# A change to a kernel

A Trainium2 kernel in raw Bass. Each change is traced through the code before it is run; then its result is given, and at the end why.

## The inputs

From the reference program:

~~~python
D_MODEL = 1024
BATCH = 1
SEQ = 512
DEPTH = 2
CHUNK = 64
N_A_LAYERS = DEPTH // 2
N_B_LAYERS = DEPTH - N_A_LAYERS
GMLP_BLOCK = 128
GMLP_WIDTH = D_MODEL
GMLP_GROUPS = 8
GMLP_GROUP_DIM = GMLP_WIDTH // GMLP_GROUPS
ATTN_HEADS = 16
HEAD_DIM = D_MODEL // ATTN_HEADS
LEFT_CHUNKS = 8
BAND_CHUNKS = LEFT_CHUNKS + 1
BAND = BAND_CHUNKS * CHUNK
REL_CLIP = 256
FFN_HIDDEN = 4 * D_MODEL
RMS_EPS = 1e-6
LN_EPS = 1e-5
NEG_INF = -1e30
DEPTH_2 = 1
Q_BLOCK = 128
ROPE_THETA = 10000.0
EPS = 1e-6
GN_EPS = 1e-5
NEG_BIG = -1e30
A_HEADS = 8
A_HEAD_DIM = 64
IDX_HEADS = 8
IDX_DIM = 64
TOPK_MAX = 256
A_WIDTH = A_HEADS * A_HEAD_DIM
R_HEADS = 4
R_QK_DIM = 128
R_V_DIM = 256
R_WIDTH = R_HEADS * R_V_DIM
D_FF = 2816
PLE_DIM = 256
IN_WIDTH = sum(IN_SPLITS)
_drawn_inputs = setup_inputs
def setup_inputs(seed=0):
    out = dict(first_inputs(seed))
    for name, value in second_inputs(seed + 1).items():
        if name != "x":
            out[name + "_2"] = value
    return out
def setup_inputs(seed=0):
    import zlib
    import numpy as np
    out = dict(_drawn_inputs(seed))
    spreads = {}
    factors = {'a_ln_b': 6.324,
     'ffn1_norm_2': 8.0,
     'mix_norm_2': 4.918,
     'ret_gn_2': 8.0,
     'ffn2_norm_2': 8.0,
     'ple_norm_2': 64.0,
     'p_2': 3.166,
     'w_ple_gate_2': 4.689,
     'w_ple_proj_2': 3.167}
    for name, (base, spread) in spreads.items():
        noise = np.random.default_rng([zlib.crc32(name.encode()), seed]).standard_normal(out[name].shape)
        drawn = base * np.exp(spread * noise) if base else spread * noise
        out[name] = __import__('jax').numpy.asarray(drawn.astype(out[name].dtype))
    for name, factor in factors.items():
        out[name] = (out[name] * factor).astype(out[name].dtype)
    return out
~~~

## The kernel

This version passes the check below. Parts that the changes do not touch are left out, as marked.

~~~python
from contextlib import ExitStack, contextmanager
import concourse.bass as bass
from concourse import mybir
F32 = mybir.dt.float32
F32R = mybir.dt.float32r
I32 = mybir.dt.int32
ALU = mybir.AluOpType
ACT = mybir.ActivationFunctionType
AX = mybir.AxisListType.X
P = 128
SEQ = 512
D = 1024
DT = D // P
TT = SEQ // P
SLOTS = 4
UNIT = DT * P
CH = 64
HD = 64
FFN_A = 4096 // P
FFN_B = 2816 // P
NEG = -1e30
TAKEN = -3e38
TWO_PI = 6.283185307179586
TWO_PI_1 = 6.28125
TWO_PI_2 = 507.0 / 2 ** 18
TWO_PI_3 = TWO_PI - TWO_PI_1 - TWO_PI_2
PI_DOWN = 3.1415925
ROUND = 12582912.0
(G_MIX0, G_MIX0_OUT, G_FFN0, G_FFN0_OUT, G_MIX1, G_MIX1_OUT, G_FFN1, G_FFN1_OUT, G_KV,
 G_B_FFN1, G_B_MIX, G_B_FFN2, G_B_PLE, G_B_FINAL, G_RET) = range(15)
C_EPS6, C_EPS5, C_INV64, C_SIGN64, C_INV128, C_SIGN128 = range(6)
def groups_of(tiles):
    return [min(DT, tiles - g) for g in range(0, tiles, DT)]
PRODUCTS = (("gmlp_v", 8), ("gmlp_u", 8), ("gmlp_out", 8), ("ffn_a0", 2 * FFN_A),
            ("att_v", 8), ("att_kq", 16), ("att_out", 8), ("ffn_a1", 2 * FFN_A),
            ("ffn_b1", 2 * FFN_B + 8 * len(groups_of(FFN_B))), ("mix_heads", 11), ("ret_qk", 8), ("ret_v", 8),
            ("ret_gate", 8), ("merge_a", 8), ("merge", 24), ("mix_out", 8), ("ffn_b2", 2 * FFN_B + 8 * len(groups_of(FFN_B))),
            ("ple", 16))
FIRST = {name: sum(n for _, n in PRODUCTS[:k]) for k, (name, _) in enumerate(PRODUCTS)}
UNITS = sum(n for _, n in PRODUCTS)
def weight_plan():
    full = UNIT
    last = groups_of(FFN_B)[-1] * P
    wide_b = 2 * FFN_B + 8 * (len(groups_of(FFN_B)) - 1)
    plan = [((FIRST["ffn_b1"] + wide_b) // 4, [full] * 4), (2, [last] * 4),
            ((FIRST["merge"] - FIRST["mix_heads"]) // 4, [full] * 4), (1, [full] * 3),
            (2, [full, full // 2, full] * 4),
            ((8 + wide_b) // 4, [full] * 4), (2, [last] * 4),
            (4, [full, full // 4] * 2)]
    assert sum(n * len(c) for n, c in plan) == UNITS
# ... lines 51 to 57 stand in the diff
PAIRS = 4
def weight_slot(u):
    for first, end, zero in WIDE:
        if first <= u < end:
            return (u - zero) % (2 * SLOTS)
    out = FIRST["mix_out"]
    if u >= out:
        return u % SLOTS + SLOTS * ((u - out) // SLOTS % 2)
    return u % SLOTS
def slot_before(u):
    return next((v for v in range(u - 1, max(-1, u - 3 * SLOTS), -1) if weight_slot(v) == weight_slot(u)
                 and (weight_slot(u) < SLOTS or u - v == 2 * SLOTS)), None)
def bank_of(u):
    return 7 if u in SPARE else u % SLOTS
class Count:
    def __init__(self, sem, n=0):
        self.sem, self.n, self.terms = sem, n, []
    def now(self, back=0):
        value = self.n - back
        for i, per in self.terms:
            if per:
                value = i * per + value
        return value
    def next(self, k=1):
        self.n += k
        return self.now()
@contextmanager
def loop(eng, times, counts):
    counts = [(c, per) for c, per in counts if per]
    starts = [c.n for c, _ in counts]
    with eng.Fori(0, times) as i:
        for c, per in counts:
            c.terms.append((i, per))
        yield i
    for (c, per), start in zip(counts, starts):
        assert c.n - start == per, (c.sem, c.n - start, per)
        c.terms.pop()
        c.n = start + times * per
def program(nc, xT, weights, gains, cols, lng, lnb, bs, wsT, rel, pos, ident_d, decay, pT, out):
    with ExitStack() as ctx:
        def at(name, kb, shape, dt=F32):
            return nc.alloc_sbuf_tensor_at(name, shape, dt, offset=16512 + int(kb * 1024))
        H = at("H", 0, [P, DT, SEQ])
        M = at("M", 16, [P, DT, SEQ])
        VT = at("VT", 16, [P, TT, D])
        MGL = at("MGL", 80, [P, DT, SEQ], F32R)
        XH = at("XH", 32, [P, DT, SEQ], F32R)
        XL = at("XL", 48, [P, DT, SEQ], F32R)
        ANG = at("ANG", 196, [P, 2, SEQ])
        HH = at("HH", 64, [P, DT, SEQ], F32R)
        HL = at("HL", 80, [P, DT, SEQ], F32R)
        LNG = at("LNG", 64, [P, D])
        LNB = at("LNB", 68, [P, D])
        BS = at("BS", 72, [P, DT, P])
        WST = at("WST", 76, [P, DT, P])
        AQIQ = at("AQIQ", 64, [P, 8, SEQ])
        AK = at("AK", 80, [P, SEQ])
        IK = at("IK", 82, [P, SEQ])
        AVW = at("AVW", 84, [P, TT, P])
        SC = at("SC", 86, [P, 1280])
        MK = at("MK", 91, [P, 1280])
        GT = at("GT", 72, [P, 4, SEQ])
        DECAY = at("DECAY", 188, [P, 4, SEQ])
        YN = at("YN", 196, [P, TT, 256])
        RH = at("RH", 144, [P, DT, SEQ], F32R)
        RL = at("RL", 16, [P, TT, D], F32R)
        GA0 = at("GA0", 72, [P, 4, SEQ])
        GA1 = at("GA1", 176, [P, 4, SEQ])
        MT = at("MT", 188, [P, 4, SEQ])
        RAW = at("RAW", 96, [P, SLOTS, UNIT])
        WH = at("WH", 112, [P, SLOTS, UNIT], F32R)
        WL = at("WL", 128, [P, SLOTS, UNIT], F32R)
# ... lines 130 to 150 left out
        SS = at("SS", 184, [P, SEQ])
        RI = at("RI", 186, [P, SEQ])
        PROB = at("PROB", 188, [P, 2, 2, SEQ])
        PROBT = at("PROBT", 196, [P, 2, SEQ])
        NMX = at("NMX", 203.875, [P, 4])
        SUMX = at("SUMX", 203.90625, [P, 4])
        RECX = at("RECX", 203.9375, [P, 4])
        ROT = at("ROT", 188, [P, 4, SEQ])
        POS = at("POS", 200, [P, SEQ], I32)
        IDENT = at("IDENT", 202, [P, P])
        ONES = at("ONES", 202.5, [P, P])
        GAIN = at("GAIN", 203, [P, 15 * DT])
        COL = at("COL", 203.5, [P, 8])
        RT = at("RT", 203.5625, [P, 8])
        TOP = at("TOP", 203.8125, [P, 8])
        BN = at("BN", 204, [P, TT, 2, 6])
        MV = at("MV", 204.25, [P, TT, 2])
        SD = at("SD", 204.3125, [P, 4])
        RSD = at("RSD", 204.375, [P, 4])
        COS64, SIN64, COS128, SIN128 = (ROT[:, n, :] for n in range(4))
        PS = ctx.enter_context(nc.psum_tensor("PS", [P, 8, SEQ], F32))
        def sem(name):
            return ctx.enter_context(nc.semaphore(name))
        landed = [sem(f"weights_landed{n}") for n in range(SLOTS)]
        high_split = sem("weights_high_split")
        weights_split = sem("weights_split")
        units_done = sem("units_done")
        evacuated = sem("evacuated")
        pool_go, act_go, dve_go = sem("pool_go"), sem("act_go"), sem("dve_go")
        in_const, in_gmlp = sem("in_const"), sem("in_gmlp")
        in_x = [sem(f"in_x{t}") for t in range(DT)]
        in_pos, in_decay, in_p = sem("in_pos"), sem("in_decay"), sem("in_p")
        in_bias = [sem(f"in_bias{a}") for a in range(2)]
        out_written = sem("out_written")
        ones_set = sem("ones_set")
        x_ready = sem("x_parts_ready")
        h_ready = sem("hidden_parts_ready")
        residual = sem("residual_ready")
        sq_ready = sem("squares_ready")
        ss_ready = sem("square_sum_ready")
        xh_ready = sem("high_ready")
        stat_ready = sem("stat_ready")
        root_ready = sem("root_ready")
        ri_ready = sem("rinv_ready")
        spread_ready, ri_copied = sem("rinv_spread"), sem("rinv_copied")
        to_act, act_out = sem("to_act"), sem("act_out")
        dve_self, act_self = sem("dve_self"), sem("act_self")
        v_normed, gate_done, gate_read = sem("v_normed"), sem("gate_done"), sem("gate_read")
        s_done2, x_done, e_done = sem("pair_scores_done"), sem("pair_biased"), sem("pair_exp_done")
        p_done, t_done2, pt_done = sem("pair_probs_ready"), sem("pair_transposed"), sem("pair_probs_t_ready")
        pv_done2, o_high, o_low = sem("pair_values_done"), sem("pair_high_ready"), sem("pair_low_ready")
        avw_done, index_ready = sem("avw_transposed"), sem("index_inputs_ready")
        index_done, relu_done, index_added = sem("index_done"), sem("relu_done"), sem("index_added")
        turned, rotated = sem("rotation_cosine_done"), sem("rotated")
        scores_masked, work_copied = sem("index_scores_masked"), sem("top_work_copied")
        ret_s, ret_p = sem("ret_scores_done"), sem("ret_decayed")
        ret_y, ret_mv, ret_sd = sem("ret_y_done"), sem("ret_variance"), sem("ret_root")
        ret_n, ret_t = sem("ret_normed"), sem("ret_transposed")
        ret_g, ret_c = sem("ret_gate_ready"), sem("ret_gated")
        ret_high, ret_low = sem("ret_high_ready"), sem("ret_low_ready")
        sums_inverted, first_scaled = sem("sparse_sums_inverted"), sem("sparse_first_scaled")
        ya_high, ya_low = sem("sparse_high_ready"), sem("sparse_low_ready")
        ga_ready, gb_ready = sem("merge_gate_a_ready"), sem("merge_gate_b_ready")
        merged, mg_high, mg_low = sem("merged"), sem("merged_high_ready"), sem("merged_low_ready")
        def gain(g, t):
            return GAIN[:, g * DT + t:g * DT + t + 1]
        def col(c):
            return COL[:, c:c + 1]
        def merge_gate(f):
            return GA0[:, f, :] if f < 4 else GA1[:, f - 4, :]
        def swapped(n):
# ... lines 222 to 227 stand in the diff
            return P * (t + 1)
        def off(t):
            return P * (t * (t + 1) // 2)
        widths = unit_widths()
        def weights_of(u):
            k = weight_slot(u)
            if k < SLOTS:
                return WH[:, k, :], WL[:, k, :]
            high = WLA[:, k - SLOTS, :] if u < 24 else \
                WHB[:, k - SLOTS, :] if 116 <= u < 120 else WH2[:, k - SLOTS, :]
            low = WLB[:, k - SLOTS, :] if 116 <= u < 120 else WLX[k - SLOTS] if 124 <= u < 128 else                 WL2[:, k - SLOTS, :]
            return high, low
        def pool_splits(u):
            return u >= UNITS or any(first <= u < end for first, end in POOL_RANGES)
        block = ctx.enter_context(nc.Block())
        @block.sync
        def _(sp):
            split = Count(weights_split)
            u = column = 0
            for times, widths in weight_plan():
                per = sum(widths)
                def body(i):
                    c = column
                    for s, w in enumerate(widths):
                        slot = (u + s) % SLOTS
                        sp.wait_ge(weights_split, split.next())
                        src = weights[:, c:c + w] if i is None else weights[:, bass.ds(i * per + c, w)]
                        sp.dma_start(RAW[:, slot, 0:w], src).then_inc(landed[slot], 16)
                        c += w
                if times == 1:
                    body(None)
                else:
                    with loop(sp, times, [(split, len(widths))]) as i:
                        body(i)
                u += times * len(widths)
                column += times * per
            sp.wait_ge(out_written, 16 * DT)
        @block.gpsimd
        def _(pool):
            pool.sem_inc(weights_split, SLOTS)
            nc.gpsimd.memset(ONES[:], 1.0).then_inc(ones_set, 1)
            pool.wait_ge(ones_set, 1)
            def split_units(u, n, step=0):
                for v in range(u, u + n):
                    w = widths[v]
                    raw = RAW[:, v % SLOTS, 0:w]
                    high, low = weights_of(v)
                    pool.wait_ge(landed[v % SLOTS], 16 * (v // SLOTS + 1) + step * 16)
                    if v == FIRST["att_out"] + SLOTS:
                        pool.wait_ge(units_done, FIRST["att_out"] + SLOTS)
                    elif slot_before(v) is not None:
                        pool.wait_ge(units_done, slot_before(v) + 1 + SLOTS + step * SLOTS)
                    nc.gpsimd.tensor_tensor(high[:, 0:w], raw, ONES[:, 0:1].to_broadcast([P, w]),
                                            ALU.mult).then_inc(high_split, 1)
                    pool.wait_ge(high_split, v + 1 + step * SLOTS)
                    nc.gpsimd.tensor_tensor(low[:, 0:w], raw, high[:, 0:w].bitcast(F32),
                                            ALU.subtract).then_inc(weights_split, 1)
            for first, end in POOL_RANGES:
                if first:
                    pool.wait_ge(weights_split, SLOTS + first)
                u = first
                while u < end:
                    same = 1
                    while u + same * SLOTS + SLOTS <= end and \
                            widths[u + same * SLOTS:][:SLOTS] == widths[u:u + SLOTS] and \
                            all(weight_slot(u + v) == v % SLOTS == (u + v) % SLOTS and
                                slot_before(u + v) == u + v - SLOTS for v in range((same + 1) * SLOTS)):
                        same += 1
                    if same > 1:
                        with pool.Fori(0, same) as i:
                            split_units(u, SLOTS, i)
# ... lines 299 to 304 left out
        def _(pe):
            pe.sem_inc(units_done, SLOTS)
# ... lines 307 to 310 left out
            def product(tiles, xh, xl, ready=None, after=None):
# ... lines 312 to 317 left out
                for k in range(tiles):
                    if ready is not None:
# ... lines 320 to 322 left out
                    if k == tiles - 1:
                        last.then_inc(units_done, 1)
# ... lines 325 to 331 left out
            def together(*units, before_last=None, high=None):
                first = split.n - SLOTS
                deepest = max(tiles for tiles, *_ in units)
                for k in range(deepest):
                    if k == deepest - 1 and before_last:
                        before_last()
                    if high:
# ... lines 339 to 348 left out
                        for s, (tiles, xh, xl, ready) in enumerate(units):
                            last = nc.tensor.matmul(PS[:, (first + s) % SLOTS, :], weights_of(first + s)[0][:, w],
                                                    xl[:, k, :], start=False, stop=(k == tiles - 1))
                            if k == tiles - 1:
                                last.then_inc(units_done, 1)
                        continue
                    for s, (tiles, xh, xl, ready) in enumerate(units):
# ... lines 356 to 361 left out
                        if all(ready is not before for *_, before in units[:s]):
# ... lines 363 to 365 left out
                        if kk == tiles - 1:
                            last.then_inc(units_done, 1)
            def products(xh, xl, ready=None, before_last=None):
                if ready is not None:
# ... lines 370 to 376 left out
            def half_by_banks():
                first = split.n
                for q in range(4):
# ... lines 380 to 383 left out
                    for j in range(TT):
# ... lines 385 to 387 left out
                        for kk in range(2):
                            k = 2 * q + kk
                            w = slice(kk * SEQ, kk * SEQ + SEQ)
                            for x, wt in (XH, high), (XH, low), (XL, high):
                                last = nc.tensor.matmul(PS[:, (first + j) % SLOTS, :], x[:, k, tok], wt[:, w],
                                                        start=(k == 0 and x is XH and wt is high),
                                                        stop=(k == DT - 1 and x is XL))
                    last.then_inc(units_done, 1)
            def token_major_half(ready=None, before_last=None, high_now=None):
                first = split.n
                for q in range(4):
# ... lines 399 to 402 left out
                    for kk in range(2):
# ... lines 404 to 409 left out
                        for passes in ((XH, high), (XH, low)), ((XL, high),):
                            if ready is not None and passes[0][0] is XL:
                                pe.wait_ge(ready.sem, ready.now(back=DT - 1 - k))
                            for j in range(TT):
                                tok = slice(j * P, j * P + P)
                                for x, wt in passes:
                                    last = nc.tensor.matmul(PS[:, (first + j) % SLOTS, :], x[:, k, tok], wt[:, w],
                                                            start=(k == 0 and x is XH and wt is high),
                                                            stop=(k == DT - 1 and x is XL))
                    last.then_inc(units_done, 1)
            def products_token_major(ready=None, before_last=None, high_now=None):
                if ready is not None:
# ... lines 422 to 491 left out
            kq0 = FIRST["att_kq"]
            out0 = FIRST["att_out"]
            def kq_tile(j):
                n, k = kq0 + j // DT, j % DT
                xh, xl = (XH, XL) if n % 2 == 0 else (HH, HL)
                if k == 0:
                    pe.wait_ge(weights_split, n + 1 + SLOTS)
                    if n >= kq0 + 2:
                        pe.wait_ge(evacuated, n + 3)
                last = three_passes(kq_bank(n), n, slice(k * P, k * P + P), xh, xl, k, k == DT - 1)
                if k == DT - 1:
                    last.then_inc(units_done, 1)
# ... lines 504 to 514 left out
            def out_tile(j):
                n, k = (out0 + j % 2, j // 2) if j < 2 * DT - 2 else (out0 + 2, j - 2 * DT + 2)
                if k == 0:
                    pe.wait_ge(weights_split, n + 1 + SLOTS)
                    pe.wait_ge(evacuated, n + 1 if n != out0 + 1 else out0 + SLOTS)
                    if n == out0 + 2:
# ... lines 521 to 524 left out
            def filler(j):
                if j < 2 * DT * DT:
                    kq_tile(j)
                elif j < 2 * DT * DT + 3 * (DT - 1):
                    out_tile(j - 2 * DT * DT)
            def pair_scores(s):
                p, t = divmod(s, TT)
                if t == 0:
                    pe.wait_ge(evacuated, kq0 + 2 * p + 2 + SLOTS)
# ... lines 534 to 577 left out
            for n in range(out0, out0 + 3):
                out_high(n, DT - 1)
            pe.wait_ge(o_low, DT)
            for n in range(out0, out0 + 3):
                out_low(n, DT - 1).then_inc(units_done, 1)
            split.n, bank.n = out0 + 3 + SLOTS, out0 + 3
            for n in range(out0 + 3, out0 + DT):
# ... lines 585 to 589 left out
                last.then_inc(units_done, 1)
# ... lines 591 to 634 left out
            def two_bank_tile(u, k, evacuations):
# ... lines 636 to 639 left out
                if k == DT - 1:
                    last.then_inc(units_done, 1)
# ... lines 642 to 734 left out
            def branch_b_product():
# ... lines 736 to 745 left out
                last.then_inc(units_done, 1)
# ... lines 747 to 768 left out
        def _(act):
# ... lines 770 to 783 left out
            def split_high(u, turn=0):
                if pool_splits(u):
                    return
                if pool_splits(u - 1):
                    act.wait_ge(high_split, u)
                slot, w = u % SLOTS, widths[u]
                act.wait_ge(landed[slot], turn * 16 + 16 * (u // SLOTS + 1))
                S.activation(weights_of(u)[0][:, 0:w], RAW[:, slot, 0:w], ACT.Copy).then_inc(high_split, 1)
# ... lines 792 to 796 left out
            def pre_norm(gs, free, ready, evacuates=None):
                act.wait_ge(units_done, free + SLOTS)
                for t in range(DT):
# ... lines 800 to 804 left out
                    if evacuates is not None:
                        split_high(evacuates + t + AHEAD)
            def branch_squares(first, m=M):
                ev.n = SLOTS + first
                for t in range(DT):
                    act.wait_ge(evacuated, ev.next())
                    square(m[:, t, :])
                    split_high(first + t + AHEAD)
# ... lines 813 to 825 left out
            def ffn(first, tiles, gated, tables=False):
# ... lines 827 to 829 left out
                def plain_units(u, n, turn):
                    for s in range(n):
# ... lines 832 to 835 left out
                        S.activation(HH[:, s, :], T[:, 1, :], ACT.Copy).then_inc(act_out, 1)
                        split_high(u + s + AHEAD, turn)
                def gated_units(u, n, turn):
                    for s in range(n):
                        act.wait_ge(evacuated, ev.next())
                        S.activation(T[:, 1, :], T[:, 0, :], ACT.Silu).then_inc(act_out, 1)
                        split_high(u + 2 * s + AHEAD, turn)
                        ev.next()
                        act.wait_ge(to_act, ta.next())
                        passed()
                        S.activation(HH[:, s, :], T[:, 2, :], ACT.Copy).then_inc(act_out, 1)
                        split_high(u + 2 * s + 1 + AHEAD, turn)
                def down_units(u, turn, tables=False):
                    for s in range(DT):
                        act.wait_ge(evacuated, ev.next())
                        if tables and s < 4:
                            act.wait_ge(to_act, ta.next())
                            S.activation(ROT[:, (1, 0, 3, 2)[s], :], ANG[:, 0, :], ACT.Sin).then_inc(act_out, 1)
                        split_high(u + s + AHEAD, turn)
                up = gated_units if gated else plain_units
                per = DT * ups + DT
                up(first, DT, 0)
                down_units(first + DT * ups, 0, tables)
                with loop(act, len(sizes) - 2, [(ev, per), (ta, DT if gated else 0),
                                                (me, 0 if gated else DT)]) as o:
                    up(first + per, DT, o * (per // SLOTS))
                    down_units(first + per + DT * ups, o * (per // SLOTS))
                up(first + per * (len(sizes) - 1), sizes[-1], 0)
            act.wait_ge(in_const, 48)
            for t in range(DT):
                act.wait_ge(in_x[t], 16)
                S.activation(XH[:, t, :], H[:, t, :], ACT.Copy, scale=gain(G_MIX0, t)).then_inc(xh_ready, 1)
                square(H[:, t, :])
            norm_rows()
            for j in range(2 * TT):
                act.wait_ge(evacuated, ev.next())
                S.activation(VT[:, j % TT, j // TT * SEQ:j // TT * SEQ + SEQ], T[:, j % 4, :],
                             ACT.Gelu_apprx_tanh).then_inc(act_out, 1)
            act.wait_ge(to_act, ta.next())
            S.activation(SD[:], MV[:, :, 1], ACT.Sqrt, bias=col(C_EPS5)).then_inc(act_out, 1)
            for f in range(DT):
                act.wait_ge(evacuated, ev.next())
                S.activation(R1[:, f, :], T[:, f % 4, :], ACT.Gelu_apprx_tanh).then_inc(act_out, 1)
            for g in range(DT):
                act.wait_ge(to_act, ta.next())
                S.activation(XH[:, g, :], T[:, g % 2, :], ACT.Copy).then_inc(xh_ready, 1)
            branch_squares(FIRST["gmlp_out"])
            branch_root()
            pre_norm([(G_FFN0, XH)], FIRST["ffn_a0"], hn)
            norm_rows()
            ffn(FIRST["ffn_a0"], FFN_A, False)
            branch_squares(FIRST["att_v"] - DT)
            branch_root()
            pre_norm([(G_KV, XH)], FIRST["att_v"], hn)
            norm_rows()
            act.wait_ge(units_done, FIRST["att_v"] + SLOTS + SLOTS)
            for t in range(DT):
                S.activation(HH[:, t, :], H[:, t, :], ACT.Copy, scale=gain(G_MIX1, t)).then_inc(xh_ready, 1)
                if t % 2 == 1:
                    split_high(FIRST["att_v"] + DT + t // 2)
            def load_bias(p):
                h = slice(2 * p, 2 * p + 2)
                to = slice(p % 2 * 2, p % 2 * 2 + 2)
                act.dma_start(BIAS[CH:P, to, :], rel[CH:P, h, :]).then_inc(in_bias[p % 2], 16)
                act.dma_start(BIAS[0:CH, to, 0:SEQ - CH], rel[0:CH, h, 0:SEQ - CH]).then_inc(in_bias[p % 2], 16)
            def high_output(p):
                act.wait_ge(pv_done2, 2 * TT * (p + 1))
                S.activation(OH[:, p, :], PS[:, p % 2, :], ACT.Copy).then_inc(o_high, 1)
            def probs_out(s):
                n = n_of(s % TT)
                for hh in range(2):
                    act.wait_ge(t_done2, 2 * s + hh + 1)
# ... lines 908 to 913 stand in the diff
            for s in range(DT * TT):
                p, t = divmod(s, TT)
                if t == 1 and p:
                    high_output(p - 1)
                if s:
                    probs_out(s - 1)
                for hh in range(2):
                    c = s % 2 * 2 + hh
                    act.wait_ge(x_done, 2 * s + hh + 1)
                    x = PROB[:, s % 2, hh, 0:n_of(t)]
                    S.activation(x, x, ACT.Exp, bias=NMX[:, c:c + 1], scale=-1.0,
# ... lines 925 to 932 stand in the diff
            norm_rows()
            ffn(FIRST["ffn_a1"], FFN_A, False)
            act.dma_start(POS[:], pos).then_inc(in_pos, 16)
            branch_squares(FIRST["ffn_b1"] - DT)
            branch_root()
            pre_norm([(G_B_FFN1, XH)], FIRST["ffn_b1"], hn)
            norm_rows()
            ffn(FIRST["ffn_b1"], FFN_B, True, tables=True)
            pre_norm([(G_B_MIX, XH)], FIRST["mix_heads"] - DT, hn, FIRST["mix_heads"] - DT)
            norm_rows()
            def swap_halves(n, u, half):
                act.wait_ge(turned, n + 1)
                if n >= 2:
                    act.wait_ge(rotated, n - 1)
                src = PS[:, u % SLOTS, :]
                for b in range(0, P, half):
                    o = b + half if b // half % 2 == 0 else b - half
                    last = S.activation(swapped(n)[o:o + half, :], src[b:b + half, :], ACT.Copy)
                last.then_inc(act_out, 1)
            heads = FIRST["mix_heads"]
            for n in range(5):
                swap_halves(n, heads + n, 32)
            def relus(first, last):
                for n in range(first, last):
                    t = n // 8
                    act.wait_ge(index_done, n + 1)
                    if n >= 4:
                        act.wait_ge(index_added, n - 3)
                    S.activation(RELU[:, n % 4, 0:n_of(t)], PS[:, 4 + n % 4, 0:n_of(t)], ACT.Relu)\
                     .then_inc(relu_done, 1)
            relus(0, 10)
            for t in range(TT):
                swap_halves(5 + t, heads + 6 + t, 32)
                act.wait_ge(scores_masked, t + 1)
                if t:
                    c = slice(off(t), off(t) + n_of(t))
                    S.activation(MK[:, c], SC[:, c], ACT.Copy).then_inc(work_copied, 1)
                relus(8 * t + 10, min(8 * t + 18, 32))
            swap_halves(9, heads + 10, 32)
            for n in range(8):
                swap_halves(10 + n, FIRST["ret_qk"] + n, 64)
            act.wait_ge(rotated, 18)
            act.dma_start(DECAY[:], decay).then_inc(in_decay, 16)
            rg0, ga0 = FIRST["ret_gate"], FIRST["merge_a"]
            def ret_silu(n):
                act.wait_ge(evacuated, rg0 + n + 1 + SLOTS)
                S.activation(GT[:, n % 4, :], GT[:, n % 4, :], ACT.Silu).then_inc(ret_g, 1)
            for h in range(4):
                ret_silu(2 * h)
                act.wait_ge(ret_mv, h + 1)
                S.activation(SD[:], MV[:, :, 1], ACT.Sqrt, bias=col(C_EPS5)).then_inc(ret_sd, 1)
                ret_silu(2 * h + 1)
                for c in range(2):
                    f = 2 * h + c
                    act.wait_ge(ret_c, f + 1)
                    S.activation(RH[:, f, :], PS[:, ret_bank(c), :], ACT.Copy, scale=gain(G_RET, f))\
                     .then_inc(ret_high, 1)
            first_step, last_step = DT * TT, DT * TT + PAIRS * TT
            def sparse_high(p):
                act.wait_ge(pv_done2, 2 * (first_step + TT * (p + 1)))
                S.activation(YAH[:, p, :], PS[:, p % 2, :], ACT.Copy).then_inc(ya_high, 1)
            def sparse_probs_out(s):
                n = n_of((s - first_step) % TT)
                for hh in range(2):
                    act.wait_ge(t_done2, 2 * s + hh + 1)
                    act.wait_ge(pv_done2, 2 * s - 1 + hh)
                    S.activation(PROBT[:, hh, 0:n], PS[:, 6 + hh, 0:n], ACT.Copy).then_inc(pt_done, 1)
            def split_behind(m):
                act.wait_ge(evacuated, ga0 + m + 1 + SLOTS)
                split_high(ga0 + m + SLOTS)
            for s in range(first_step, last_step):
                p, t = divmod(s - first_step, TT)
# ... lines 1005 to 1024 left out
            for f in range(DT):
# ... lines 1026 to 1029 left out
                split_high(u + SLOTS)
                act.wait_ge(evacuated, ev.next())
                split_high(u + 1 + SLOTS)
                act.wait_ge(evacuated, ev.next())
                split_high(u + 2 + SLOTS)
                act.wait_ge(merged, f + 1)
                S.activation(MGH[:, f, :], MT[:, 3, :], ACT.Copy).then_inc(mg_high, 1)
            act.wait_ge(units_done, FIRST["mix_out"] + SLOTS)
            for u in range(FIRST["mix_out"] + SLOTS, FIRST["mix_out"] + 2 * SLOTS):
                split_high(u)
# ... lines 1040 to 1049 left out
            for t in range(DT):
                act.wait_ge(evacuated, ev.next())
                S.activation(T[:, 3, :], T[:, 2, :], ACT.Sigmoid).then_inc(act_out, 1)
                split_high(FIRST["ple"] + 2 * t + AHEAD)
# ... lines 1054 to 1056 left out
                split_high(FIRST["ple"] + 2 * t + 1 + AHEAD)
# ... lines 1058 to 1063 left out
        def _(dve):
            dve.sem_inc(evacuated, SLOTS)
            V = nc.vector
            done = Count(units_done, SLOTS)
# ... lines 1068 to 1076 left out
            def unit(shift=0):
                bank = bank_of(done.n - SLOTS + shift)
                dve.wait_ge(units_done, done.next())
                return PS[:, bank, :]
            def split_low(u, turn=0):
                if pool_splits(u):
                    return
                if pool_splits(u - 1):
                    dve.wait_ge(weights_split, SLOTS + u)
                slot, w = u % SLOTS, widths[u]
                dve.wait_ge(high_split, turn * SLOTS + u + 1)
                high, low = weights_of(u)
                V.tensor_tensor(low[:, 0:w], RAW[:, slot, 0:w], high[:, 0:w].bitcast(F32),
                                ALU.subtract).then_inc(weights_split, 1)
# ... lines 1091 to 1138 left out
            def branch(u, added, m=M, shift=0):
                for t in range(DT):
# ... lines 1141 to 1146 left out
                    split_low(u + t + AHEAD)
            def ffn(first, tiles, gated, tail, tables=False):
# ... lines 1149 to 1154 left out
                def plain_units(u, n, turn):
                    for s in range(n):
# ... lines 1157 to 1160 left out
                        split_low(u + s + AHEAD, turn)
                def gated_units(u, n, turn):
                    for s in range(n):
                        src = unit()
                        V.tensor_tensor(T[:, 0, :], src, RI[:], ALU.mult).then_inc(evacuated, 1)
                        split_low(u + 2 * s + AHEAD, turn)
# ... lines 1167 to 1172 left out
                        split_low(u + 2 * s + 1 + AHEAD, turn)
                def down_units(u, turn, added, tables=False):
                    for s in range(DT):
# ... lines 1176 to 1182 left out
                        split_low(u + s + AHEAD, turn)
# ... lines 1184 to 1217 left out
            def half_step(u, gs):
                for t in range(DT + 1):
# ... lines 1220 to 1229 left out
                    if t:
                        square_and_rest(t - 1, gs)
                        split_low(u + t - 1 + AHEAD)
# ... lines 1233 to 1236 left out
            for half in range(2):
                first = done.n
                dve.wait_ge(units_done, done.next(4))
# ... lines 1240 to 1267 left out
                    dve.wait_ge(gate_done, g + 1)
                    dve.wait_ge(to_act, 1 + g)
                    V.tensor_tensor(T[:, 2, :].rearrange("p (n i) -> p n i", i=P),
                                    PS[:, 4 + g % 4, :].rearrange("p (n i) -> p n i", i=P),
                                    BS[:, g:g + 1, :].to_broadcast([P, TT, P]), ALU.add).then_inc(gate_read, 1)
                    dve.wait_ge(gate_read, g + 1)
                    V.tensor_tensor(T[:, g % 2, :], T[:, 2, :], R1[:, g, :], ALU.mult).then_inc(to_act, 1)
                if g:
                    dve.wait_ge(xh_ready, xh.next())
                    V.tensor_tensor(XL[:, g - 1, :], T[:, (g - 1) % 2, :], XH[:, g - 1, :].bitcast(F32),
                                    ALU.subtract).then_inc(x_ready, 1)
            branch(FIRST["gmlp_out"], False)
            branch_rinv()
            post_and_pre(G_MIX0_OUT, x_parts(G_FFN0))
            rinv()
            ffn(FIRST["ffn_a0"], FFN_A, False, lambda u: branch(u, True))
            branch_rinv()
            post_and_pre(G_FFN0_OUT, x_parts(G_KV))
            recip()
            sp_.next()
            def token_major(half, to):
                first = done.n
                dve.wait_ge(units_done, done.next(4))
                for j in range(TT):
                    V.tensor_scalar(VT[:, j, half * SEQ:half * SEQ + SEQ], PS[:, (first + j) % SLOTS, :],
                                    RT[:, 4 + j:5 + j], None, ALU.mult).then_inc(evacuated, 1)
            token_major(0, VT)
            dve.wait_ge(ri_copied, rc.next())
            for t in range(DT):
                low_part(t, G_MIX1, HH, HL, h_ready)
                if t % 2 == 1:
                    split_low(FIRST["att_v"] + DT + t // 2)
            token_major(1, VT)
            link(V.memset(BIAS[0:CH, :, SEQ - CH:SEQ], NEG))
            kq0, out0 = FIRST["att_kq"], FIRST["att_out"]
            def take_k(p):
                dve.wait_ge(units_done, done.next())
                V.tensor_tensor(KQ[:, p % 2, :], PS[:, kq_bank(kq0 + 2 * p), :], RI[:], ALU.mult).then_inc(evacuated, 1)
            def take_q(p):
                dve.wait_ge(units_done, done.next())
                V.scalar_tensor_tensor(KQ[:, 2 + p % 2, :], PS[:, kq_bank(kq0 + 2 * p + 1), :], HD ** -0.5, RI[:], ALU.mult, ALU.mult)\
                 .then_inc(evacuated, 1)
            def low_output(p):
                dve.wait_ge(o_high, p + 1)
                t = slice(p * P, p * P + P)
                V.tensor_tensor(OL[:, :, t], PS[:, p % 2, :].rearrange("p (t n) -> p t n", t=TT),
                                OH[:, p, :].rearrange("p (t n) -> p t n", t=TT).bitcast(F32), ALU.subtract)\
                 .then_inc(o_low, 1)
            take_k(0)
            take_q(0)
            for s in range(DT * TT):
                p, t = divmod(s, TT)
                n = n_of(t)
                if t == 0:
                    dve.wait_ge(in_bias[p % 2], 32 * (p // 2 + 1))
                for hh in range(2):
                    c = s % 2 * 2 + hh
                    dve.wait_ge(s_done2, 2 * s + hh + 1)
                    if s >= 2:
                        dve.wait_ge(t_done2, 2 * s - 3 + hh)
                    V.tensor_tensor_reduce(PROB[:, s % 2, hh, 0:n], PS[:, 4 + hh, 0:n],
                                           BIAS[:, p % 2 * 2 + hh, SEQ - n:SEQ],
                                           -1.0, 3e38, ALU.add, ALU.min, NMX[:, c:c + 1]).then_inc(x_done, 1)
                if t == 1 and p < DT - 1:
                    take_k(p + 1)
                if t == 3 and p < DT - 1:
                    take_q(p + 1)
                if t == 1 and p:
                    low_output(p - 1)
                for hh in range(2):
                    c = s % 2 * 2 + hh
                    x = PROB[:, s % 2, hh, 0:n]
# ... lines 1340 to 1346 stand in the diff
            rinv()
            ffn(FIRST["ffn_a1"], FFN_A, False, lambda u: branch(u, True))
            branch_rinv()
            post_and_pre(G_FFN1_OUT, x_parts(G_B_FFN1))
            rinv()
            ffn(FIRST["ffn_b1"], FFN_B, True, lambda u: half_step(u, x_parts(G_B_MIX)), tables=True)
            recip()
            sp_.next()
            dve.wait_ge(ri_copied, rc.next())
            for n in range(4):
                V.tensor_tensor(ROT[:, n, :], ROT[:, n, :], PS[:, 5, :], ALU.mult).then_inc(dve_self, 1)
            dve.wait_ge(dve_self, me.next(4))
            def cosine_part(n, cos, scale):
                if n >= 2:
                    dve.wait_ge(rotated, n - 1)
                V.scalar_tensor_tensor(T[:, n % 2 * 2, :], unit(), scale, cos, ALU.mult, ALU.mult).then_inc(turned, 1)
            def sine_part(n, dst, sin, scale):
                dve.wait_ge(act_out, ao.next())
                V.scalar_tensor_tensor(swapped(n), swapped(n), scale, sin, ALU.mult, ALU.mult).then_inc(evacuated, 1)
                dve.wait_ge(evacuated, FIRST["mix_heads"] + n + 1 + (n > 4) + SLOTS)
                V.tensor_tensor(dst, swapped(n), T[:, n % 2 * 2, :], ALU.add).then_inc(rotated, 1)
            cosine_part(0, COS64, HD ** -0.5)
            for n in range(4):
                cosine_part(n + 1, COS64, HD ** -0.5 if n < 3 else 1.0)
                sine_part(n, AQIQ[:, 4 + n, :], SIN64, HD ** -0.5)
            sine_part(4, IK[:], SIN64, 1.0)
            dve.wait_ge(rotated, 4)
            V.tensor_tensor(T[:, 2, :], unit(), RI[:], ALU.mult).then_inc(evacuated, 1)
            dve.wait_ge(avw_done, 1)
            link(V.tensor_copy(AVW[:].rearrange("p t n -> p (t n)"), PS[:, 7, :]))
            V.tensor_scalar(AVW[:, :, HD:HD + 8], AVW[:, :, HD:HD + 8], 8 ** -0.5, None, ALU.mult)\
             .then_inc(index_ready, 1)
            dve.wait_ge(index_ready, 1)
            def index_adds(t, first, last):
                s = SC[:, off(t):off(t) + n_of(t)]
                for h in range(first, last):
                    n = 8 * t + h
                    w = AVW[:, t, HD + h:HD + h + 1]
                    dve.wait_ge(relu_done, n + 1)
                    if h == 0:
                        V.tensor_scalar(s, RELU[:, n % 4, 0:n_of(t)], w, None, ALU.mult).then_inc(index_added, 1)
                    else:
                        dve.wait_ge(index_added, n)
                        V.scalar_tensor_tensor(s, RELU[:, n % 4, 0:n_of(t)], w, s, ALU.mult, ALU.add)\
                         .then_inc(index_added, 1)
                if last == 8:
                    dve.wait_ge(index_added, 8 * t + 8)
                    V.memset(s[0:CH, n_of(t) - CH:n_of(t)], NEG).then_inc(scores_masked, 1)
            index_adds(0, 0, 8)
            for t in range(TT):
                cosine_part(5 + t, COS64, HD ** -0.5)
                if t < TT - 1:
                    index_adds(t + 1, 0, 2)
                sine_part(5 + t, AQIQ[:, t, :], SIN64, HD ** -0.5)
                if t < TT - 1:
                    index_adds(t + 1, 2, 8)
            cosine_part(9, COS64, 1.0)
            sine_part(9, AK[:], SIN64, 1.0)
            def take(first, rounds):
                for r in range(first, first + rounds):
                    t = 1 + r // 16
                    if r % 16 == 0:
                        dve.wait_ge(work_copied, t)
                    work = MK[:, off(t):off(t) + n_of(t)]
                    link(V.max(TOP[:], work))
                    link(V.match_replace(work, TOP[:], work, TAKEN))
            for n in range(8):
                scale = 1.0 if n % 2 == 0 else P ** -0.5
                cosine_part(10 + n, COS128, scale)
                take(3 * n, 2)
                sine_part(10 + n, R1[:, n, :], SIN128, scale)
# ... lines 1418 to 1438 left out
            def two_bank_unit(u, dst):
                dve.wait_ge(units_done, done.next())
# ... lines 1441 to 1488 left out
            for s in range(first_step, last_step):
# ... lines 1490 to 1509 left out
                if t % 2 == 1 and s > first_step + 2:
                    split_low(ga0 + (s - first_step - 3) // 2 + SLOTS)
            two_bank_unit(ga0 + DT - 1, merge_gate(DT - 1))
            sparse_low(PAIRS - 1)
            split_low(ga0 + DT - 1 + SLOTS)
            for f in range(DT):
                u = FIRST["merge"] + 3 * f
                V.tensor_tensor(MT[:, 0, :], unit(), RI[:], ALU.mult).then_inc(evacuated, 1)
                split_low(u + SLOTS)
# ... lines 1519 to 1521 left out
                split_low(u + 1 + SLOTS)
# ... lines 1523 to 1527 left out
                split_low(u + 2 + SLOTS)
# ... lines 1529 to 1531 left out
            for u in range(FIRST["mix_out"] + SLOTS, FIRST["mix_out"] + 2 * SLOTS):
                split_low(u)
            for t in range(DT + 1):
                if t < DT:
                    V.tensor_tensor(H[:, t, :], unit(), H[:, t, :], ALU.add).then_inc(evacuated, 1)
                if t:
                    pre_tile(t - 1, x_parts(G_B_FFN2))
                    split_low(FIRST["mix_out"] + t - 1 + AHEAD)
# ... lines 1540 to 1546 left out
            for t in range(DT):
# ... lines 1548 to 1553 left out
                split_low(FIRST["ple"] + 2 * t + AHEAD)
                add_square(t == 0)
                split_low(FIRST["ple"] + 2 * t + 1 + AHEAD)
# ... lines 1557 to 1673 left out
~~~

## The check

Each version is built for the chip and then run in the instruction-level simulator with its race detector on. The run must end, and the outputs must be finite and agree with the reference within bounds. A version can fail by a data race, a semaphore race, a deadlock, NaN or inf, wrong values, a read of memory that it has not written, or a refusal by the build. The simulator fills memory that was never written with NaN and refuses most reads of bytes that still belong to an earlier tile.

## Change 1, to the kernel above

~~~diff
--- before.py
+++ after.py
@@ -51,7 +51,7 @@
     return plan
 def unit_widths():
     return [w for times, widths in weight_plan() for _ in range(times) for w in widths]
-POOL_RANGES = ((0, 28), (100, 124), (256, 295))
+POOL_RANGES = ((0, 28), (256, 295))
 AHEAD = 8
 WIDE = ((20, 96, 16), (116, 256, 112))
 SPARE = (28, 124, 188, 331)
@@ -222,6 +222,10 @@
             return T[:, n % 2 * 2 + 1, :] if n < 10 else PS[:, 4 + n % 2, :]
         def ret_bank(c):
             return (7, 1)[c]
+        def ahead_of(s):
+            if s < DT * TT - 4:
+                return None if s % 2 else FIRST["att_kq"] + SLOTS + s // 2
+            return FIRST["att_out"] + 2 + s - (DT * TT - 4)
         def kq_bank(n):
             return 2 + n % 2 + (4 if n < FIRST["att_kq"] + 2 else 0)
         def n_of(t):
@@ -908,6 +912,11 @@
                     if s:
                         act.wait_ge(pv_done2, 2 * s - 1 + hh)
                     S.activation(PROBT[:, hh, 0:n], PS[:, 6 + hh, 0:n], ACT.Copy).then_inc(pt_done, 1)
+            def split_ahead(s):
+                v = ahead_of(s)
+                if v is not None:
+                    act.wait_ge(units_done, min(v - SLOTS + 1, FIRST["att_out"]) + SLOTS)
+                    split_high(v)
             act.wait_ge(units_done, FIRST["att_kq"] + SLOTS)
             load_bias(0)
             load_bias(1)
@@ -925,8 +934,11 @@
                                  accum_out=SUMX[:, c:c + 1]).then_inc(e_done, 1)
                 if t == TT - 1 and p + 2 < DT:
                     load_bias(p + 2)
+                split_ahead(s)
             probs_out(DT * TT - 1)
             high_output(DT - 1)
+            for v in (6, 7):
+                split_high(FIRST["att_out"] + v)
             branch_squares(FIRST["att_out"], m=M2)
             branch_root()
             pre_norm([(G_FFN1, XH)], FIRST["ffn_a1"], hn)
@@ -1340,7 +1352,11 @@
                     dve.wait_ge(e_done, 2 * s + hh + 1)
                     link(V.reciprocal(RECX[:, c:c + 1], SUMX[:, c:c + 1]))
                     V.tensor_scalar(x, x, RECX[:, c:c + 1], None, ALU.mult).then_inc(p_done, 1)
+                if ahead_of(s) is not None:
+                    split_low(ahead_of(s))
             low_output(DT - 1)
+            for v in (6, 7):
+                split_low(out0 + v)
             branch(FIRST["att_out"], False, m=M2, shift=2)
             branch_rinv()
             post_and_pre(G_MIX1_OUT, x_parts(G_FFN1), m=M2)
~~~

### Trace

1. The hunks, in order:
 - `POOL_RANGES` loses `(100, 124)`. Units 100 to 123 leave GpSimd, so every `pool_splits` guard for them now opens.
 - `ahead_of(s)` is new: a map from attention step to unit.
 - ACT gains `split_ahead(s)`: waits on `units_done` and `landed`, writes the high part, increments `high_split`.
 - ACT calls `split_ahead(s)` at the end of each of 32 steps, then `split_high` for 118 and 119 after `high_output(DT - 1)`.
 - DVE calls `split_low(ahead_of(s))` at the end of each step, then 118 and 119 after `low_output(DT - 1)`. It writes the low part and increments `weights_split`.

2. Unit bases from `PRODUCTS`: ffn_a0 24, att_v 88, att_kq 96, att_out 112, ffn_a1 120, ffn_b1 184, mix_heads 252. Is each of 100 to 123 split exactly once, in order? `ahead_of`: s=0 gives 100, s=2 gives 101, s=14 gives 107, s=26 gives 113, odd s below 28 gives None. s=28, 29, 30, 31 give 114, 115, 116, 117. The tails give 118 and 119. `branch_squares(FIRST["att_out"], m=M2)` calls `split_high(first + t + AHEAD)`, 120 to 127, and `branch(FIRST["att_out"], ...)` does the same for the low part. Before that, the att_v loops reach 96 to 99 and the call with first 80 covers 88 to 95. `ffn(FIRST["ffn_a1"], ...)` starts at 128. No gap or repeat in the printed calls.

3. The counts. DVE waits `high_split >= u + 1`; ACT now raises it once per unit, in unit order, so 101 means unit 100. `weights_split` goes up in unit order on DVE, matching PE's `n + 1 + SLOTS`. Could two engines raise one of these unordered? GpSimd's next range starts with `pool.wait_ge(weights_split, SLOTS + first)`, 260, which needs units through 255. At 28 the guard `pool_splits(u - 1)` still fires. At 124 it no longer fires, but the preceding increments come from the same engine. No mixed counting.

4. Does a high part overwrite weights PE still reads? Units 96 to 115 have slot u % 4, so the previous user of v is v-4. The wait is `min(v - SLOTS + 1, 112) + 4`: for 100, 101, so unit 96 is done; for 107, 108, unit 103; for 114, 115, unit 110; for 115, 116, unit 111. The increment sits on a unit's last matmul, and the Trainium skill's TensorE page says matmuls start and complete in program order. DVE's low write follows `high_split`, hence the same wait. Closed.

5. Units 116 to 119 have slots 4 to 7, in `WHB` and `WLB`, whose addresses are left out. The removed Pool path waited `units_done >= 116` at 116, and `slot_before` gives None for 117 to 119: the candidate eight back, 109 for 117, has slot 1. The new code waits min(113, 112) + 4 = 116 at 116 and the same at 117; 118 and 119 come later on the same queue. DVE follows through `high_split`. So the new writes have at least the ordering of the old ones towards PE.

6. Units 120 to 123 return to slots 0 to 3, whose last users are 112 to 115. `branch_squares` sets `ev.n = SLOTS + first` and waits `evacuated` at 117 for t=0, meaning unit 112 was consumed by DVE after its `units_done`. Unit 123 waits for unit 115. DVE's `branch` takes the unit and then waits `high_split`. Ordered.

7. RAW: SP waits `weights_split` u + 1 before loading unit u, i.e. unit u-4 split. The low part is the last reader, and its instruction waits for the high part. ACT waits `landed` 16 * (u // 4 + 1): unit 100 needs 416 on slot 0. For 116 at s=30, SP needs 112 split, which happened at s=24. For 119 it needs 115, at s=29. No stall there.

8. Can ACT's new wait on `units_done` form a cycle? At s=4q it needs unit 96 + 2q. DVE's `take_k(p + 1)` at step 4p+1 consumes unit 98 + 2p, so 96 + 2q was taken at step 4q-3. At s=4q+2 unit 97 + 2q was taken at step 4q-1. ACT has passed `x_done` of step s, which DVE issued after those takes. First trips: s=0 needs 96, s=2 needs 97, both taken before the loop. Last: s=28 needs 110, taken at step 25; s=29 and later need 111, taken at step 27. The wait is already met every time.

9. Can PE block on a weight that DVE splits too late? `kq_tile` waits `evacuated` n + 3 for n >= 98, so unit n-2 is evacuated. Unit 100 needs 98, taken in step 1; its weight is split at the end of step 0. Unit 107 needs 105 = 99 + 2*3, taken in step 15; it is split at step 14. Unit 111 needs 109, step 23; split at step 22. So the evacuation wait always dominates. Units 98 and 99 are split before the loop.

10. The att_out fillers: 112 and 113 are split at steps 24 and 26. Tile j=1, unit 113, waits `evacuated` 116, reached by `take_q(7)` in step 27, after both splits. Tile j=0 needs step 24; the filler call sites are left out. It follows unit 111's tiles, and unit 111 cannot start before step 23's take; 133 fillers over 32 steps place j=0 near step 28. Unit 114 starts at j=14, behind 112 and 113 at k=6; that k reads output pair 6, whose low half DVE writes in step 29 by `low_output(p - 1)`, after step 28's `split_low(114)`. Units 115 to 119 come after `pe.wait_ge(o_low, DT)`; their splits do not wait for those products. No cycle seen.

11. Within DVE's step, `split_low(ahead_of(s))` waits for ACT's `split_ahead(s)`. ACT reaches that after `probs_out(s - 1)` and the two Exps, which need `x_done(s)` and PE's values and transposes of earlier steps, and no DVE work later than this split. At the tail ACT's `high_output(7)` needs `pv_done2` only. The pair cannot lock.

12. Legality: `S.activation(..., ACT.Copy)` from RAW into F32R, and the DVE subtract with a bitcast, are the forms already used for 28 to 99, SBUF only, so no PSUM bank is added. `S`, `out0` and `ahead_of` are defined before use; `widths` at program level keeps its meaning, since SP's loop binds its own. No allocation grows.

13. The riskiest new access is ACT's write of unit 116 into `WHB`, closed towards PE by `units_done >= 116`, the same bound as before. The remaining uncertainty is the unseen filler placement around unit 112. The forecast is a pass.

Verdict before the run: it passes the check (chance of passing: 86 in 100).

### Result

The version passed the check. It also gave the right result on a Trainium2 chip.

## Why change 1 passed

A near version deadlocked:

~~~text
DeadlockException: Deadlock detected!
simulate(): machine quiescent with 18 timeline(s) still parked — deadlock:
  Core 0: DVE waits for PL, PL waits for DVE.
  The program has branches, so an instruction said to be still to come may never run.
  Core 0: DVE is stuck at I-15726 (TensorTensor, kernel.py:1100): weights_high_split (Sem104) is 116 and must be >= 117. PL I-596 (TensorTensor, kernel.py:280) would add 1, but comes 1 instruction after I-595, where PL is stuck; 250 more instructions would add to it.
[cut]
~~~

From that version to this one:

~~~diff
--- before.py
+++ after.py
@@ -223,4 +223,8 @@
         def ret_bank(c):
             return (7, 1)[c]
+        def ahead_of(s):
+            if s < DT * TT - 4:
+                return None if s % 2 else FIRST["att_kq"] + SLOTS + s // 2
+            return FIRST["att_out"] + 2 + s - (DT * TT - 4)
         def kq_bank(n):
             return 2 + n % 2 + (4 if n < FIRST["att_kq"] + 2 else 0)
@@ -910,11 +914,8 @@
                     S.activation(PROBT[:, hh, 0:n], PS[:, 6 + hh, 0:n], ACT.Copy).then_inc(pt_done, 1)
             def split_ahead(s):
-                if s % 2 == 0:
-                    v = FIRST["att_kq"] + SLOTS + s // 2
-                    act.wait_ge(units_done, v - SLOTS + 1 + SLOTS)
+                v = ahead_of(s)
+                if v is not None:
+                    act.wait_ge(units_done, min(v - SLOTS + 1, FIRST["att_out"]) + SLOTS)
                     split_high(v)
-                elif s > 28:
-                    act.wait_ge(units_done, FIRST["att_out"] + SLOTS)
-                    split_high(FIRST["att_out"] + SLOTS + (s - 29) // 2)
             act.wait_ge(units_done, FIRST["att_kq"] + SLOTS)
             load_bias(0)
@@ -1352,8 +1353,6 @@
                     link(V.reciprocal(RECX[:, c:c + 1], SUMX[:, c:c + 1]))
                     V.tensor_scalar(x, x, RECX[:, c:c + 1], None, ALU.mult).then_inc(p_done, 1)
-                if s % 2 == 0:
-                    split_low(kq0 + SLOTS + s // 2)
-                elif s > 28:
-                    split_low(out0 + SLOTS + (s - 29) // 2)
+                if ahead_of(s) is not None:
+                    split_low(ahead_of(s))
             low_output(DT - 1)
             for v in (6, 7):
~~~

The version passed, on the chip too. The place that could most easily break is the order of units in two plain counters. DVE's `split_low(u)` waits `high_split` at `u + 1`, and `split_high` adds 1 for whichever unit it splits, so ACT and DVE must walk the units in ascending order. `ahead_of` ensures this: even steps give 100 to 113, then `FIRST["att_out"] + 2 + s - (DT * TT - 4)` gives 114, 115, 116, 117 at s=28 to 31, and the tails give 118 and 119. This rule comes from the code.

The near version's two branches gave 114 at s=28, 116 at s=29, 115 at s=30. After ACT's split of 116 the counter was 115 + 1 = 116. DVE at s=29 waited for 117, as the message says of I-15726. By the code, the missing increment is ACT's for unit 115 at s=30, behind that step's `x_done`, which DVE issues only after the blocked instruction. The message instead names GpSimd's I-596 as the instruction that would add 1; GpSimd's range from 256 first waits on `weights_split` at 260, which cannot come while DVE is stuck. What the cut text says of ACT is not shown.

The trace in hindsight. Steps 2 and 3 decided it: they list 114 to 117 in order and tie the counters to unit order.

Step 4: "Units 96 to 115 have slot u % 4, so the previous user of v is v-4" is false for 96 to 99. Unit 92 has slot 4, and unit 96's previous user is 88. For 100 to 115, the units that this change moves in that span, v-4 is right.

Step 10's "133 fillers over 32 steps" and "near step 28" are guesses: the call sites are left out. 133 is 149 less 16 tiles assumed done earlier, which would put j=0 near step 27. That the k=6 tiles of units 112 and 113 read output pair 6 also rests on left-out lines. The result settles the doubt about filler placement around unit 112.

To carry over. When a change moves weight splits into another loop, list the unit that each step splits on both engines: a counter waited on as unit + 1 deadlocks if a later unit is split before an earlier one that sits behind the waiting engine.
